# Two-layer modulated transformer with gated feed-forward and recurrent/attention mixing

A Trainium2 kernel in Tile, and a series of changes to it. Each change is traced through the code, then its result is given.

The kernel keeps the token state transposed in `XT` and runs, for each of two layers, a gated feed-forward block, a mixer (`hgrn`, `mlstm`, attention and gated branches) and a second feed-forward block. Weights other than those of the modulation units and the `OFF_GATE` columns of `w_in` arrive by DMA on the sync queue into `raw` tiles and are split into a high and a low F32R part, so that `mm3` and `proj_tok` form each product with three matmuls into PSUM. The columns of `mods` (shift, scale and gate for each sublayer) come from 72 small modulation units; eight run before the first block, and the other 64 are spread over the blocks through the list `fillers` and, for loads made early, the list `ahead`. Large intermediates share the 30 slots of the slab pool, and `Carriers` hands out a fixed set of slabs in rotation inside `mix`. The framework orders all accesses by recorded dependencies and by slots, which go to the tiles of a tag in the order of their first writes.

## The inputs

The reference program's inputs, by name, type and shape:

~~~text
x: float32 [1, 256, 1024]
c: float32 [1, 1024]
ctx: float32 [1, 256, 1024]
c_ctx: float32 [1024]
w_ada: float32 [2, 1024, 9216]
b_ada: float32 [2, 9216]
norm_pre: float32 [2, 3, 1024]
norm_post: float32 [2, 3, 1024]
ffn_w1: float32 [2, 2, 1024, 2816]
ffn_w3: float32 [2, 2, 1024, 2816]
ffn_w2: float32 [2, 2, 2816, 1024]
w_in: float32 [2, 1024, 7184]
att_sink: float32 [2, 8]
ml_conv: float32 [2, 3, 512]
ml_f_bias: float32 [2, 2, 4]
ml_norm: float32 [2, 512]
hg_lb_logits: float32 [2, 256]
hg_norm: float32 [2, 512]
w_branch_att: float32 [2, 512, 1024]
w_branch_ml: float32 [2, 512, 1024]
w_branch_hg: float32 [2, 512, 1024]
w_out: float32 [2, 1024, 1024]
~~~

## The kernel

This version passes the check below. Parts that the changes do not touch are left out, as marked.

~~~python
import numpy as np
import concourse.bacc as bacc
import concourse.bass as bass
import concourse.tile as tile
from concourse import mybir
from concourse.bass_utils import run_bass_kernel_spmd
F32 = mybir.dt.float32
F32R = mybir.dt.float32r
I32 = mybir.dt.int32
U8 = mybir.dt.uint8
AF = mybir.ActivationFunctionType
ALU = mybir.AluOpType
AX = mybir.AxisListType
PSUM = bass.MemoryType.PSUM
D = 1024
KD = 8
LX = 256
LC = 256
T = LC + LX
DFF = 2816
KF = DFF // 128
DEPTH = 2
EPS = 1e-6
GRID_W = 64
ROPE_BASE = 10000.0
OFF_AQ, OFF_AK, OFF_MQ, OFF_MV, OFF_MO = 0, 512, 768, 1280, 1792
OFF_GATE, OFF_HQ, OFF_HF, OFF_HI, OFF_HG, OFF_BR = 2304, 2320, 2576, 3088, 3600, 4112
C_ID, C_SEL, C_M = 0, 128, 130
NCONST = 386
R_MLN, R_HGN, R_CONV = 0, 8, 16
XS = (256, 512, 0)
CS = (0, 256, 1)
NSLAB = 30
NCAR = 17
NRAW, NHI = 3, 4
ACC, BX, MX = 3, 2, 3
FIN = ((11, 1, 10, 1), (4, 0, 8, 0), (4, 0, 12, 1), (0, 0, 0, 0))
MIXB = (8, 4)
def consts():
    cf = np.zeros((128, NCONST), np.float32)
    i = np.arange(128)
    cf[:, C_ID:C_ID + 128] = np.eye(128)
    cf[:, C_M:C_M + 128] = np.where(i[None, :] <= i[:, None], 0.0, -1e30)
    cf[:, C_M + 128:C_M + 256] = np.where(i[None, :] >= i[:, None], 0.0, -1e30)
    for s in range(2):
        cf[:, C_SEL + s] = (i % 32 == s)
    rows = LX // GRID_W
    row = np.repeat(np.arange(rows, dtype=np.float32), GRID_W)
    col = np.tile(np.arange(GRID_W, dtype=np.float32), rows)
    inv = (np.float32(ROPE_BASE) ** (-np.arange(16, dtype=np.float32) / np.float32(16))).astype(np.float32)
    dp = i % 64
    pos = np.where((dp < 32)[:, None], row[None, :], col[None, :]).astype(np.float32)
    ang = (pos * inv[dp % 16][:, None]).astype(np.float32)
    sgn = np.where(dp % 32 < 16, -1.0, 1.0)[:, None]
    cos = np.cos(ang.astype(np.float64)).astype(np.float32)
    sin = (np.sin(ang.astype(np.float64)) * sgn).astype(np.float32)
    rope = np.stack([cos * np.float32(0.125), sin * np.float32(0.125), cos, sin], axis=1).astype(np.float32)
    lv = np.zeros((128, 7, 128), np.float32)
    for n in range(7):
        h = 1 << n
        lv[:, n, :] = (i[:, None] // (2 * h) == i[None, :] // (2 * h)) & (i[:, None] // h != i[None, :] // h)
    return cf, lv, rope
def body(tc, I, out, dbg=None):
    nc = tc.nc
    with tc.tile_pool(name="cst", bufs=1) as cst, \
            tc.tile_pool(name="slab", bufs=NSLAB) as slabp, \
            tc.tile_pool(name="tmp", bufs=4) as tmpp, \
            tc.tile_pool(name="sm", bufs=8) as smp, \
            tc.tile_pool(name="stg", bufs=3) as stg, \
            tc.tile_pool(name="acc", bufs=ACC, space=PSUM) as accp, \
            tc.tile_pool(name="bx", bufs=BX, space=PSUM) as bxp, \
            tc.tile_pool(name="mx", bufs=MX, space=PSUM) as mxp:
        cnt = [0]
        def nm(p):
            cnt[0] += 1
            return f"{p}{cnt[0]}"
        def slab(dt=F32, shape=(128, 2, 512)):
            return slabp.tile(list(shape), dt, name=nm("s"), tag="s")
        def tmp(shape=(128, 512)):
            return tmpp.tile(list(shape), F32, name=nm("t"), tag="t")
        def tmb(shape=(128, 512)):
            return tmpp.tile(list(shape), F32, name=nm("u"), tag="u")
        def small(shape, dt=F32):
            return smp.tile(list(shape), dt, name=nm("m"), tag="m")
        def acc(shape=(128, 512)):
            return accp.tile(list(shape), F32, name=nm("a"), tag="a")
        def bx(shape=(128, 512)):
            return bxp.tile(list(shape), F32, name=nm("b"), tag="b")
        def mx(shape=(128, 512)):
            return mxp.tile(list(shape), F32, name=nm("x"), tag="x")
        def mark(label):
            if dbg is not None:
                dbg.append((label, nc.cur_bb.bb.instructions[-1].name))
        def cap(t, p0, np_, base, dims):
            v = t[p0:p0 + np_]
            return bass.AP(v.tensor, v.offset + base, [list(v.ap[0])] + [list(d) for d in dims])
        mm = nc.tensor.matmul
        V = nc.vector
        S = nc.scalar
        G = nc.gpsimd
        cf = cst.tile([128, C_M], F32, name="cf")
        nc.sync.dma_start(cf, I["cf"][:, 0:C_M])
        idr = cst.tile([128, 128], F32R, name="idr")
        mkr = cst.tile([128, 2, 128], F32R, name="mkr")
        lvm = cst.tile([128, 7, 128], U8, name="lvm")
        ident = cf[:, C_ID:C_ID + 128]
        ones = cst.tile([128, 1], F32, name="ones")
        V.memset(ones, 1.0)
        one1 = ones[:, 0:1]
        XT = cst.tile([128, KD, T], F32, name="XT")
        mods = [cst.tile([128, 72, 2], F32, name=f"mod{l}") for l in range(DEPTH)]
        nsink = cst.tile([128, DEPTH, 8], F32, name="nsink")
        fbias = cst.tile([64, DEPTH], F32, name="fbias")
        sc = cst.tile([128, KD, 32], F32, name="sc")
        lbc = cst.tile([128, 2, 2], F32, name="lbc")
        par = {}
        def rows_to_cols(parts, n, name, dma):
            t = tmp((128, 128))
            for r0, cnt_, src in parts:
                dma(t[r0:r0 + cnt_], src)
            ps = mx((128, n))
            nc.tensor.transpose(ps, t[:n, :], ident[:n, :n])
            c = cst.tile([128, n], F32, name=name)
            V.tensor_copy(c, ps)
            return c
        def setup_cond():
            c = rows_to_cols([(0, 8, I["c"].rearrange("b (k p) -> (b k) p", p=128)),
                              (8, 8, I["c_ctx"].rearrange("(k p) -> k p", p=128))], 16, "cc", nc.sync.dma_start)
            V.memset(sc, 0.0)
            S.activation(sc[:, :, 0:2], c.rearrange("p (s k) -> p k s", s=2), AF.Silu)
            par["b0"] = rows_to_cols([(0, 72, I["b_ada"][0].rearrange("(k p) -> k p", p=128))], 72, "pb0", nc.scalar.dma_start)
            par["pre"] = rows_to_cols([(0, 48, I["norm_pre"].rearrange("l s (k p) -> (l s k) p", p=128))], 48, "ppre",
                                      nc.scalar.dma_start)
        def setup_params():
            q = nc.gpsimd
            dma = q.dma_start
            par["post"] = rows_to_cols([(0, 48, I["norm_post"].rearrange("l s (k p) -> (l s k) p", p=128))], 48, "ppost", dma)
            par["b1"] = rows_to_cols([(0, 72, I["b_ada"][1].rearrange("(k p) -> k p", p=128))], 72, "pb1", dma)
            par["mix"] = rows_to_cols([(0, 8, I["ml_norm"].rearrange("l (k p) -> (l k) p", p=128)),
                                       (8, 8, I["hg_norm"].rearrange("l (k p) -> (l k) p", p=128)),
                                       (16, 24, I["ml_conv"].rearrange("l w (k p) -> (l w k) p", p=128)),
                                       (40, 4, I["hg_lb_logits"].rearrange("l (k p) -> (l k) p", p=128))], 44, "pmix", dma)
            lraw = slab(shape=(128, 7, 128))
            dma(lraw, I["lv"])
            V.tensor_copy(lvm, lraw)
            mraw = tmp((128, 256))
            dma(mraw, I["cf"][:, C_M:NCONST])
            V.tensor_copy(idr, ident)
            V.tensor_copy(mkr, mraw.rearrange("p (a b) -> p a b", a=2))
            for l in range(DEPTH):
                dma(nsink[:, l, :], I["att_sink"][l:l + 1, :].to_broadcast([128, 8]))
            V.tensor_scalar(nsink, nsink, -1.0, None, op0=ALU.mult)
            V.memset(fbias, 0.0)
            for l in range(DEPTH):
                for d in range(2):
                    dma(fbias[32 * d:32 * d + 4, l:l + 1], I["ml_f_bias"][l, d].rearrange("(h o) -> h o", o=1))
            lg = par["mix"][:, 40:44]
            a, b = lg[:, 0:2], lg[:, 2:4]
            m, ea, eb = small((128, 2)), small((128, 2)), small((128, 2))
            V.tensor_tensor(m, a, b, op=ALU.max)
            V.tensor_tensor(ea, a, m, op=ALU.subtract)
            V.tensor_tensor(eb, b, m, op=ALU.subtract)
            S.activation(ea, ea, AF.Exp)
            S.activation(eb, eb, AF.Exp)
            V.tensor_tensor(m, ea, eb, op=ALU.add)
            V.reciprocal(m, m)
            V.tensor_tensor(ea, ea, m, op=ALU.mult)
            V.tensor_tensor(eb, eb, m, op=ALU.mult)
            V.tensor_tensor(eb, ea, eb, op=ALU.add)
            V.tensor_tensor(lbc[:, 0, :], eb, ea, op=ALU.subtract)
            V.tensor_scalar(lbc[:, 1, :], lbc[:, 0, :], -1.0, 1.0, op0=ALU.mult, op1=ALU.add)
        def load_tokens():
            src = [I["ctx"][0, 0:128], I["ctx"][0, 128:256], I["x"][0, 0:128], I["x"][0, 128:256]]
            tiles = []
            for a in src:
                t = slab(shape=(128, 1024))
                nc.sync.dma_start(t, a)
                tiles.append(t)
            for d in range(KD):
                ps = acc()
                for b in range(4):
                    nc.tensor.transpose(ps[:, 128 * b:128 * b + 128], tiles[b][:, 128 * d:128 * d + 128], ident)
                if d % 2:
                    V.tensor_copy(XT[:, d, :], ps)
                else:
                    S.copy(XT[:, d, :], ps)
        def raw_load(src, nk, t=None):
            if t is None:
                t = stg.tile([128, 4, 256], F32, name=nm("raw"), tag="raw", bufs=NRAW)
            nc.sync.dma_start(t[:, :nk], src.rearrange("(k p) c -> p k c", p=128))
            return t
        def unit(src, nk, hold=False, eng=None):
            res = []
            for b in range(0, nk, 4):
                n = min(4, nk - b)
                raw = raw_load(src[128 * b:128 * (b + n)], n)
                if hold:
                    hi, lo = slab(F32R, (128, 4, 256)), slab(F32R, (128, 4, 256))
                else:
                    hi = stg.tile([128, 4, 256], F32R, name=nm("wh"), tag="wh", bufs=NHI)
                    lo = stg.tile([128, 4, 256], F32R, name=nm("wl"), tag="wl", bufs=NHI)
                S.copy(hi[:, :n], raw[:, :n])
                (eng or V).tensor_tensor(lo[:, :n], raw[:, :n], hi[:, :n].bitcast(F32), op=ALU.subtract)
                res += [(hi[:, i], lo[:, i]) for i in range(n)]
            return res
        def mm3(ps, w, c0, h, a, b, first, last):
            n = len(w)
            for i in range(n):
                hi, lo = w[i]
                hi, lo = hi[:, c0:c0 + 128], lo[:, c0:c0 + 128]
                mm(ps, hi, h[i][:, 0, a:b], start=first and i == 0, stop=False)
                mm(ps, hi, h[i][:, 1, a:b], start=False, stop=False)
                mm(ps, lo, h[i][:, 0, a:b], start=False, stop=last and i == n - 1)
        def mod_load(l, u, own):
            return [raw_load(I["w_ada"][l, 512 * i:512 * i + 512, 256 * u:256 * u + 256], 4,
                             slab(shape=(128, 4, 256)) if own else None) for i in range(2)]
        def mod_unit(l, u, own=False):
            raw = mod_load(l, u, own)
            with tc.high_priority():
                mod_mm(l, u, raw, V.tensor_copy)
        def mod_mm(l, u, raw, copy):
            if True:
                bank = mx()
                ps = bank[:, 0:256]
                for k in range(KD):
                    j = 32 * (k % 4)
                    mm(ps[j:j + 32, :], sc[:, k, :], raw[k // 4][:, k % 4, :], start=k < 4, stop=k >= 4, tile_position=(0, j))
                sb = tmp((128, 256))
                copy(sb, ps)
                p2 = bank[:, 256:260].rearrange("p (i s) -> p i s", i=2)
                for i in range(2):
                    mm(p2[:, i, :], sb[:, 128 * i:128 * i + 128], cf[:, C_SEL:C_SEL + 2], start=True, stop=True)
                V.tensor_tensor(mods[l][:, 2 * u:2 * u + 2, :], p2, par[f"b{l}"][:, 2 * u:2 * u + 2, None].to_broadcast([128, 2, 2]),
                                op=ALU.add)
        def gvec(name, r0, n):
            return par[name][:, r0:r0 + n, None].to_broadcast([128, n, 2])
        def pre_cols(l, j, d0, n):
            A = small((128, n, 2))
            V.scalar_tensor_tensor(A, mods[l][:, 24 * j + 8 + d0:24 * j + 8 + d0 + n, :], 1.0, gvec("pre", 8 * (3 * l + j) + d0, n),
                                   op0=ALU.add, op1=ALU.mult)
            return A
        def post_cols(l, j, w):
            g = small((128, 8, 2))
            V.scalar_tensor_tensor(g, mods[l][:, 24 * j + 16:24 * j + 24, :], w, gvec("post", 8 * (3 * l + j), 8),
                                   op0=ALU.mult, op1=ALU.mult)
            return g
        def rsqrt_cols(ps, n, scale):
            t, i1, y, b = small((128, n)), small((128, n), I32), small((128, n)), small((128, n))
            V.tensor_scalar(t, ps, scale, EPS, op0=ALU.mult, op1=ALU.add)
            V.tensor_scalar(i1, t.bitcast(I32), 1, None, op0=ALU.logical_shift_right)
            V.tensor_scalar(y.bitcast(I32), i1, -1.0, float(0x5F3759DF), op0=ALU.mult, op1=ALU.add)
            V.tensor_scalar(t, t, -0.5, None, op0=ALU.mult)
            for _ in range(3):
                V.tensor_tensor(b, y, y, op=ALU.mult)
                V.tensor_tensor(b, b, t, op=ALU.mult)
                V.scalar_tensor_tensor(y, b, 1.5, y, op0=ALU.add, op1=ALU.mult)
            return y
        def row_bcast(y, j0, nb, ps):
            for b in range(nb):
                mm(ps[:, 128 * b:128 * b + 128], y[:, j0 + b:j0 + b + 1].to_broadcast([128, 128]), ident, start=True, stop=True)
        def col_sums(ps, j0, sq, nb, first, last):
            for b in range(nb):
                mm(ps[:, j0 + b:j0 + b + 1], sq[:, 128 * b:128 * b + 128], one1, start=first and b == 0, stop=last and b == nb - 1)
        class Pre:
            def __init__(self, l, j):
                self.l, self.j = l, j
                self.h = [None] * KD
                self.A = None
            def chunk(self, d, A, st, r):
                lo, hi, s = st
                if self.h[d] is None:
                    self.h[d] = slab(F32R)
                h, B = self.h[d], mods[self.l][:, 24 * self.j + d, s:s + 1]
                u = tmp((128, 256))
                V.scalar_tensor_tensor(u, XT[:, d, lo:hi], A[:, s:s + 1], r, op0=ALU.mult, op1=ALU.mult)
                S.activation(h[:, 0, lo:hi], u, AF.Identity, bias=B, scale=1.0)
                V.scalar_tensor_tensor(h[:, 1, lo:hi], u, B, h[:, 0, lo:hi].bitcast(F32), op0=ALU.add, op1=ALU.subtract)
            def run(self, st, r):
                if self.A is None:
                    self.A = pre_cols(self.l, self.j, 0, KD)
                for d in range(KD):
                    self.chunk(d, self.A[:, d, :], st, r)
        def square_sum(dst, a, b, eng):
            S.activation(dst[:, a:b], XT[:, 0, a:b], AF.Square)
            for d in range(1, KD):
                q = tmp()
                S.activation(q[:, a:b], XT[:, d, a:b], AF.Square)
                eng.tensor_tensor(dst[:, a:b], dst[:, a:b], q[:, a:b], op=ALU.add)
        class Post:
            def __init__(self, l, j, w, streams):
                self.mk = (l, j, w)
                self.streams = streams
                self.cs = {}
            def begin(self, y, st):
                self.y = y
                self.aY, self.aG, self.aX, self.SX = st
                a, b = self.streams[0][0], self.streams[-1][1]
                square_sum(self.SX, a, b, G)
                R = smp.tile([128, KD, 2, 3], F32, name=nm("R"), tag="R", bufs=2)
                g = post_cols(*self.mk)
                V.memset(R[:, :, :, 0:1], 1.0)
                V.tensor_copy(R[:, :, :, 2], g)
                V.tensor_tensor(R[:, :, :, 1], g, g, op=ALU.mult)
                self.R = R
            def chunk(self, d, ps, sts):
                R = self.R
                y = self.y(d)
                a, b = sts[0][0], sts[-1][1]
                for lo, hi, s in sts:
                    S.activation(y[:, lo:hi], ps[:, lo:hi], AF.Copy, scale=R[:, d, s, 2:3])
                if d < 6:
                    qy, qg, qx = (self.aY, self.aG, self.aX) if d == 0 else (tmb(), tmp(), tmb())
                    S.activation(qy[:, a:b], ps[:, a:b], AF.Square)
                    for lo, hi, s in sts:
                        S.activation(qg[:, lo:hi], ps[:, lo:hi], AF.Square, scale=R[:, d, s, 2:3])
                    V.tensor_tensor(qx[:, a:b], XT[:, d, a:b], y[:, a:b], op=ALU.mult)
                    if d:
                        for acc_, q, e in ((self.aY, qy, V), (self.aG, qg, G), (self.aX, qx, G)):
                            e.tensor_tensor(acc_[:, a:b], acc_[:, a:b], q[:, a:b], op=ALU.add)
                    return
                for lo, hi, s in sts:
                    qy, qx = tmp((128, 256)), tmb((128, 256))
                    S.activation(qy, ps[:, lo:hi], AF.Square)
                    V.tensor_tensor(qx, ps[:, lo:hi], XT[:, d, lo:hi], op=ALU.mult)
                    if d == 6:
                        cs = self.cs[s] = mx((128, 2, 4))
                        for i, q in ((3, self.SX), (0, self.aY), (1, self.aG), (2, self.aX)):
                            for t in range(2):
                                mm(cs[:, t, i:i + 1], q[:, lo + 128 * t:lo + 128 * t + 128], one1, start=i == 3 and t == 0, stop=False)
                    cs = self.cs[s]
                    for t in range(2):
                        tk = slice(128 * t, 128 * t + 128)
                        mm(cs[:, t, 0:2], qy[:, tk], R[:, d, s, 0:2], start=False, stop=False)
                        mm(cs[:, t, 2:3], qx[:, tk], R[:, d, s, 2:3], start=False, stop=d == 7 and t == 1)
            def finish(self, st, pre):
                lo, hi, s = st
                t = small((128, 2, 4))
                V.tensor_scalar(t, self.cs[s], 1.0 / D, None, op0=ALU.mult)
                y1 = rsqrt_cols(t[:, :, 0], 2, 1.0)
                r = mx((128, 256))
                row_bcast(y1, 0, 2, r)
                if pre is not None:
                    m = small((128, 2))
                    V.tensor_tensor(m, t[:, :, 1], y1, op=ALU.mult)
                    V.scalar_tensor_tensor(m, t[:, :, 2], 2.0, m, op0=ALU.mult, op1=ALU.add)
                    V.tensor_tensor(m, m, y1, op=ALU.mult)
                    V.tensor_tensor(m, m, t[:, :, 3], op=ALU.add)
                    V.tensor_scalar(m, m, 0.0, None, op0=ALU.max)
                    y2 = rsqrt_cols(m, 2, 1.0)
                    r2 = mx((128, 256))
                    row_bcast(y2, 0, 2, r2)
                for d in range(KD):
                    yt = self.y(d)[:, lo:hi]
                    xt = XT[:, d, lo:hi]
                    V.tensor_tensor(yt, yt, r, op=ALU.mult)
                    G.tensor_tensor(xt, xt, yt, op=ALU.add)
                    if pre is not None:
                        if pre.A is None:
                            pre.A = pre_cols(pre.l, pre.j, 0, KD)
                        pre.chunk(d, pre.A[:, d, :], st, r2)
        fillers = []
        ahead = []
        def fill(n=1):
            for _ in range(n):
                if fillers:
                    mod_unit(*fillers.pop(0))
        def preload(n):
            for _ in range(n):
                if fillers:
                    m = fillers.pop(0)
                    ahead.append((*m, mod_load(*m, True)))
        def flush(n):
            for _ in range(n):
                if ahead:
                    mod_mm(*ahead.pop(0), S.copy)
        def passes(accs, h, sts):
            n = len(ahead)
            for i, (lo, hi, _) in enumerate(sts):
                flush(-(-n // len(sts)))
                grp = accs[:ACC]
                for i in range(KD):
                    for ps, w, c0 in grp:
                        mm3(ps[:, lo:hi], w[i:i + 1], c0, h[i:i + 1], lo, hi, i == 0, i == KD - 1)
                for ps, w, c0 in accs[ACC:]:
                    mm3(ps[:, lo:hi], w, c0, h, lo, hi, True, True)
        def ffn(l, f, h, post, streams, pre):
            a, b = streams[0][0], streams[-1][1]
            W1, W3, W2 = I["ffn_w1"][l, f], I["ffn_w3"][l, f], I["ffn_w2"][l, f]
            g = []
            def gate(p1, p3):
                t = tmb()
                S.activation(t[:, a:b], p1[:, a:b], AF.Silu)
                V.tensor_tensor(t[:, a:b], t[:, a:b], p3[:, a:b], op=ALU.mult)
                gt = slab(F32R)
                S.copy(gt[:, 0, a:b], t[:, a:b])
                V.tensor_tensor(gt[:, 1, a:b], t[:, a:b], gt[:, 0, a:b].bitcast(F32), op=ALU.subtract)
                g.append(gt)
            for gi in range(KF // 2):
                cols = slice(256 * gi, 256 * gi + 256)
                if gi == 0:
                    eg = G if FIN[2 * l + f][3] else None
                    u1, u3 = unit(W1[:, cols], KD, eng=eg), unit(W3[:, cols], KD, eng=eg)
                    ps = [acc(), acc(), acc(), acc()]
                    passes([(ps[0], u1, 0), (ps[1], u1, 128), (ps[2], u3, 0), (ps[3], u3, 128)], h, streams)
                else:
                    u1 = unit(W1[:, cols], KD)
                    ps = [acc(), acc()]
                    for c in range(2):
                        mm3(ps[c][:, a:b], u1, 128 * c, h, a, b, True, True)
                    u3 = unit(W3[:, cols], KD)
                    ps += [acc(), acc()]
                    for c in range(2):
                        mm3(ps[2 + c][:, a:b], u3, 128 * c, h, a, b, True, True)
                for c in range(2):
                    gate(ps[c], ps[2 + c])
                if gi < FIN[2 * l + f][0]:
                    fill(1)
            st = [slab(), slab()]
            ys = {}
            def ysl(d):
                if d // 2 not in ys:
                    ys[d // 2] = slab()
                return ys[d // 2][:, d % 2]
            for dg in range(4):
                cols = slice(256 * dg, 256 * dg + 256)
                if dg == 0:
                    post.begin(ysl, [st[i // 2][:, i % 2] for i in range(4)])
                ps = [acc(), acc()]
                groups = [streams] if dg < 3 else [[st] for st in streams]
                for sts in groups:
                    a, b = sts[0][0], sts[-1][1]
                    for k0 in range(0, KF, 8):
                        nk = min(8, KF - k0)
                        u2 = unit(W2[128 * k0:128 * (k0 + nk), cols], nk, eng=G if dg == 3 and sts is groups[-1] else None)
                        for c in range(2):
                            mm3(ps[c][:, a:b], u2, 128 * c, g[k0:k0 + nk], a, b, k0 == 0, k0 + nk == KF)
                    for c in range(2):
                        post.chunk(2 * dg + c, ps[c], sts)
                    if dg == 3:
                        post.finish(sts[0], pre)
                if dg < 3:
                    fill(FIN[2 * l + f][1])
            preload(FIN[2 * l + f][2])
        def proj(Win, col0, n, h, a, b, cb):
            for u in range(n):
                w = unit(Win[:, col0 + 256 * u:col0 + 256 * u + 256], KD)
                for c in range(2):
                    ps = acc()
                    mm3(ps[:, a:b], w, 128 * c, h, a, b, True, True)
                    cb(2 * u + c, ps)
        def proj_tok(Win, col0, h, dst):
            for u in range(2):
                w = unit(Win[:, col0 + 256 * u:col0 + 256 * u + 256], KD)
                for t in range(4):
                    ps = acc((128, 256))
                    tk = slice(128 * t, 128 * t + 128)
                    for k in range(KD):
                        hi, lo = w[k]
                        mm(ps, h[k][:, 0, tk], hi, start=k == 0, stop=False)
                        mm(ps, h[k][:, 0, tk], lo, start=False, stop=False)
                        mm(ps, h[k][:, 1, tk], hi, start=False, stop=k == KD - 1)
                    S.copy(dst[t // 2][:, t % 2, 256 * u:256 * u + 256], ps)
        def split_to(dst, src):
            S.copy(dst[0], src)
            V.tensor_tensor(dst[1], src, dst[0].bitcast(F32), op=ALU.subtract)
        def readout(O, hds, gcol, res, a, b):
            n = (b - a) // 128
            cs = mx((128, 4 * len(hds)))
            for i, hd in enumerate(hds):
                t = tmp()
                S.activation(t[:, a:b], O[i][:, a:b], AF.Square)
                col_sums(cs, n * i, t[:, a:b], n, i == 0, i == len(hds) - 1)
                S.activation(res[hd][:, a:b], O[i][:, a:b], AF.Copy, scale=par["mix"][:, gcol + hd:gcol + hd + 1])
            y = rsqrt_cols(cs[:, :n * len(hds)], n * len(hds), 1.0 / 128)
            for i, hd in enumerate(hds):
                r = mx()
                row_bcast(y, n * i, n, r[:, a:b])
                V.tensor_tensor(res[hd][:, a:b], res[hd][:, a:b], r[:, a:b], op=ALU.mult)
        class Carriers:
            def __init__(self, n):
                self.t = [slab() for _ in range(n)]
                self.f4 = list(range(n))
                self.f2 = []
            def lowest(self):
                self.low = min(getattr(self, 'low', 99), len(self.f4))
            def a4(self):
                i = self.f4.pop(0)
                self.lowest()
                return (self.t[i], i, None)
            def a2(self):
                if not self.f2:
                    i = self.f4.pop(0)
                    self.f2 += [(i, 0), (i, 1)]
                i, k = self.f2.pop(0)
                return (self.t[i][:, k], i, k)
            def free(self, *hs):
                for _, i, k in hs:
                    if k is None:
                        self.f4.append(i)
                    elif (i, 1 - k) in self.f2:
                        self.f2.remove((i, 1 - k))
                        self.f4.append(i)
                    else:
                        self.f2.append((i, k))
        def r32(t):
            return t.bitcast(F32R)
        def mix(l, h, post, need_c, pre):
            streams = [CS, XS] if need_c else [XS]
            a, b = streams[0][0], 512
            st0 = 0 if need_c else 1
            nst = 2 - st0
            Win = I["w_in"][l]
            C = Carriers(NCAR)
            FBh, KSh, QPh, HVh = ([C.a4(), C.a4()] for _ in range(4))
            Fb, KS, QP, HV = ([t[0] for t in x] for x in (FBh, KSh, QPh, HVh))
            def cb_hf(i, ps):
                d, ci = i // 2, i % 2
                f, k = Fb[ci][:, 1 - d, :], KS[ci][:, d, :]
                S.activation(f, ps, AF.Sigmoid)
                S.activation(k, ps, AF.Sigmoid, scale=-1.0)
                if l > 0:
                    lb, om = lbc[:, 0, ci:ci + 1], lbc[:, 1, ci:ci + 1]
                    V.tensor_scalar(f, f, om, lb, op0=ALU.mult, op1=ALU.add)
                    V.tensor_scalar(k, k, om, None, op0=ALU.mult)
            us = [unit(Win[:, OFF_HF + 256 * u:OFF_HF + 256 * u + 256], KD, eng=G) for u in range(2)]
            ps = [acc() for _ in range(4)]
            passes([(ps[i], us[i // 2], 128 * (i % 2)) for i in range(4)], h, [CS, XS])
            for i in range(4):
                cb_hf(i, ps[i])
            hqs = [C.a2(), C.a2()]
            def cb_hq(i, ps):
                t, q = tmb(), hqs[i][0]
                S.activation(t[:, a:b], ps[:, a:b], AF.Sigmoid)
                V.scalar_tensor_tensor(q[:, a:b], ps[:, a:b], 0.125, t[:, a:b], op0=ALU.mult, op1=ALU.mult)
                for d in range(2):
                    V.tensor_tensor(QP[i][:, d, a:b], q[:, a:b], Fb[i][:, d, a:b], op=ALU.mult)
            proj(Win, OFF_HQ, 1, h, a, b, cb_hq)
            proj_tok(Win, OFF_HI, h, HV)
            resh = [C.a4(), C.a4()]
            res_hg = [resh[i // 2][0][:, i % 2] for i in range(4)]
            def hgrn(ci):
# ... lines 542 to 544 left out
                A, ACX = [Ah[0][0], Ah[1][0]], Ah[2][0]
                kch = [C.a2(), C.a2()]
                tot = Fb[ci]
                def level(kt, qap, n):
                    for e in range(2):
                        ps = (bx if e else mx)((128, 4, 128))
                        for bk in range(2 * st0, 4):
                            mm(ps[:, bk, :], kt[64 * e:64 * e + 64, 128 * bk:128 * bk + 128], qap(e, bk), start=True, stop=True)
                        src = ps.rearrange("p (s k) c -> p s k c", s=2)[:, st0:2]
                        dst = cap(A[e], 0, 128, 512 * st0, [[512, nst], [384, 2], [1, 128]])
                        if n is None:
                            S.copy(dst, src)
                        else:
                            V.copy_predicated(dst, lvm[:, n, None, None, :].to_broadcast([128, nst, 2, 128]), src)
                kd = kch[1][0]
                G.tensor_tensor(kd[:, a:b], ks[:, 0, a:b], ks[:, 1, a:b], op=ALU.add)
                level(kd, lambda e, bk: q[64 * e:64 * e + 64, 128 * bk:128 * bk + 128], None)
                for n in range(9):
# ... lines 563 to 587 left out
                    if n < 8:
# ... lines 589 to 598 left out
                        t2 = smp.tile([128, 2, nb // 2], F32, name=nm("tot"), tag=f"tot{n}", bufs=2 if n > 2 else 1) if n else tmp((128, 2, 256))
# ... lines 600 to 602 left out
                O = []
# ... lines 604 to 618 left out
            MQ, MK = MQh[0], MKh[0]
            for ci in range(2):
                mark(f"hgrn{l}")
                O = hgrn(ci)
# ... lines 623 to 645 left out
            MV = [t[0] for t in MVh]
# ... lines 647 to 675 left out
            o32b = ones[32:64, 0:1].to_broadcast([32, 256])
            def scans(dst, src, op1):
                V.tensor_tensor_scan(dst[0:32], o32, src[0:32], 0.0, ALU.mult, op1)
                V.tensor_tensor_scan(dst[32:64, 255::-1], o32b, src[32:64, 255::-1], 0.0, ALU.mult, op1)
                V.tensor_tensor_scan(dst[32:64, 511:255:-1], o32b, src[32:64, 511:255:-1], dst[32:64, 0:1], ALU.mult, op1)
# ... lines 681 to 692 left out
            mcol = smp.tile([128, 2, 4, 2, 4], F32, name=nm("mcol"), tag="mcol", bufs=1)
# ... lines 694 to 699 left out
            RNG = {2: ((0, 384), (0, 512)), 3: ((0, 512), (128, 512)), 0: ((0, 128), (0, 256)), 1: ((0, 256), (128, 256))}
            DIAG = {2: 0, 3: 384, 0: 0, 1: 128}
            POS = (2, 0, 1, 3)
            BKS = (2, 3) + ((0, 1) if need_c else ())
# ... lines 704 to 785 left out
            for hd in range(4):
                mark(f"mlstm{l}")
                O = mlstm(hd)
                readout([O], [hd], R_MLN + 4 * l, res_ml, a, b)
            C.free(MQh, MKh, *MVh)
            Y = [t[0] for t in Yh]
# ... lines 792 to 794 left out
                def put(i, v):
                    rs[i] = slab(F32R)
                    split_to((rs[i][:, 0, a:b], rs[i][:, 1, a:b]), v)
# ... lines 798 to 801 left out
                    def cb_gate(i, ps):
                        t = tmb()
                        S.activation(t[:, a:b], ps[:, a:b], AF.Sigmoid)
                        if silu:
                            V.tensor_tensor(t[:, a:b], t[:, a:b], ps[:, a:b], op=ALU.mult)
                        V.tensor_tensor(t[:, a:b], t[:, a:b], res[i][:, a:b], op=ALU.mult)
                        put(i, t[:, a:b])
# ... lines 809 to 811 left out
                    def cb_br(i, ps):
                        S.activation(sg[i][:, a:b], ps[:, a:b], AF.Sigmoid)
# ... lines 814 to 833 left out
            AQ, AKK = [t[0] for t in AQh], AKh[0]
            AV = AVh[0].rearrange("p (b c) -> p b c", b=4)
            rtab = rth[0].rearrange("p a (b c) -> p (a b) c", b=2)
            nc.sync.dma_start(rtab, I["rope"])
            def rope(dst, ps, lo, n):
                x, t = tmb((128, 256)), tmb((128, 256))
                cs_, sn_ = rtab[:, 2 * n, :], rtab[:, 2 * n + 1, :]
                S.copy(x, ps[:, 256:512])
                V.stream_shuffle(t, x, [(i + 16) % 32 for i in range(32)])
                V.tensor_tensor(x, x, cs_, op=ALU.mult)
                V.tensor_tensor(t, t, sn_, op=ALU.mult)
                V.tensor_tensor(dst[:, 256:512], x, t, op=ALU.add)
                if lo == 0:
                    S.activation(dst[:, 0:256], ps[:, 0:256], AF.Copy, scale=0.125 if n == 0 else 1.0)
# ... lines 848 to 866 left out
            def attention(j):
                o = mx()
                for e in range(2):
# ... lines 870 to 905 left out
                    for bk in range(b0, 4):
                        t = pr[bk]
                        V.tensor_scalar(t, t, rs[:, bk:bk + 1], None, op0=ALU.mult)
                        n = 4 if bk >= 2 else 2
                        pt = mx((128, n, 128))
                        for s in range(n):
                            nc.tensor.transpose(pt[:, s, :], t[:, 128 * s:128 * s + 128], ident)
                        S.copy((PTx if bk >= 2 else PTc)[:, :, 128 * (bk % 2):128 * (bk % 2) + 128], pt)
                    gc = slice(64 * g, 64 * g + 64)
                    tp = (0, 64 * e)
                    if need_c:
                        for s in range(2):
                            mm(o[p0, 0:256], AV[:, s, gc], PTc[:, s, :], start=s == 0, stop=s == 1, tile_position=tp)
                    for s in range(4):
                        mm(o[p0, 256:512], AV[:, s, gc], PTx[:, s, :], start=s == 0, stop=s == 3, tile_position=tp)
                    C.free(*ph, *pth)
                S.copy(res_at[j][:, a:b], o[:, a:b])
            mark(f"att{l}")
            for j in range(4):
                attention(j)
            C.free(*AQh, AKh, AVh)
            mark(f"GBml{l}")
            gate_branch(1, 1, OFF_MO, False, res_ml, resm, "w_branch_ml")
            mark(f"GBat{l}")
            gate_branch(2, 0, None, False, res_at, resa, "w_branch_att")
            mark(f"wout{l}")
            sth = [C.a4(), C.a4()]
            post.begin(lambda d: Y[d // 2][:, d % 2], [sth[i // 2][0][:, i % 2] for i in range(4)])
            ws = []
            for dg in range(4):
                ws.append(unit(I["w_out"][l][:, 256 * dg:256 * dg + 256], KD, dg > 0 and need_c))
                if dg == 0 or not need_c:
                    for c in range(2):
                        ps = acc()
                        mm3(ps[:, a:b], ws[dg], 128 * c, yh, a, b, True, True)
                        post.chunk(2 * dg + c, ps, streams)
            for st in streams:
                if need_c:
                    for dg in range(1, 4):
                        for c in range(2):
                            ps = acc()
                            mm3(ps[:, st[0]:st[1]], ws[dg], 128 * c, yh, st[0], st[1], True, True)
                            post.chunk(2 * dg + c, ps, [st])
                post.finish(st, pre)
            preload(MIXB[l])
        mark("setup")
        setup_cond()
        load_tokens()
        both = [CS, XS]
        pre = Pre(0, 0)
        sx = tmb()
        square_sum(sx, 0, 512, V)
        cs0 = mx((128, 4))
        col_sums(cs0, 0, sx, 4, True, True)
        y0 = rsqrt_cols(cs0, 4, 1.0 / D)
        rr0 = mx()
        row_bcast(y0, 0, 4, rr0)
        mark("mod0")
        for u in range(4):
            mod_unit(0, u, True)
            mod_unit(0, 4 + u, True)
            A = pre_cols(0, 0, 2 * u, 2)
            for i in range(2):
                for st in both:
                    pre.chunk(2 * u + i, A[:, i, :], st, rr0[:, st[0]:st[1]])
        setup_params()
        fillers += [(0, u) for u in range(8, 36)]
        fillers += [(1, u) for u in range(36)]
        for l in range(DEPTH):
            last = l == DEPTH - 1
            sts = [XS] if last else both
            mark(f"F0_{l}")
            pm = Pre(l, 1)
            ffn(l, 0, pre.h, Post(l, 0, 0.5, both), both, pm)
            mark(f"hgproj{l}")
            pf = Pre(l, 2)
            mix(l, pm.h, Post(l, 1, 1.0, sts), not last, pf)
            mark(f"F1_{l}")
            pre = Pre(l + 1, 0) if not last else None
            ffn(l, 1, pf.h, Post(l, 2, 0.5, sts), sts, pre)
        for t in range(2):
            o = slab(shape=(128, 1024))
            for g in range(2):
                ps = mx()
                for d in range(4):
                    nc.tensor.transpose(ps[:, 128 * d:128 * d + 128], XT[:, 4 * g + d, 256 + 128 * t:384 + 128 * t], ident)
                V.tensor_copy(o[:, 512 * g:512 * g + 512], ps)
            nc.sync.dma_start(out[0, 128 * t:128 * t + 128], o)
def kernel(**inputs):
    arrays = {k: np.asarray(v) for k, v in inputs.items()}
    arrays["cf"], arrays["lv"], arrays["rope"] = consts()
    nc = bacc.Bacc("TRN2", target_bir_lowering=False, num_devices=1)
    io = {k: nc.dram_tensor(f"in_{k}_dram", v.shape, mybir.dt.from_np(v.dtype), kind="ExternalInput").ap() for k, v in arrays.items()}
    out = nc.dram_tensor("out_0_dram", (1, LX, D), F32, kind="ExternalOutput").ap()
    with tile.TileContext(nc) as tc:
        body(tc, io, out)
    r = run_bass_kernel_spmd(nc, [{f"in_{k}_dram": v for k, v in arrays.items()}], core_ids=[0])
    return np.asarray(r.results[0]["out_0_dram"]).reshape(1, LX, D)
~~~

## The check

Each version is built for the chip and then run in the instruction-level simulator with its race detector on. The run must end, and the outputs must be finite and agree with the reference within bounds. A version can fail by a data race (a PSUM bank conflict among them), a semaphore race, a deadlock, NaN or inf, wrong values, a read of memory that it has not written, or a refusal by the build. The simulator fills memory that was never written with NaN and refuses most reads of bytes that still belong to an earlier tile. Tile gives a tile its slot at its first write; tiles of one tag take their slots in the order in which the code first writes them, while other ready work may be reordered; a deadlock over slots is found when the kernel is built.

## Change 1, to the kernel above

~~~diff
--- before.py
+++ after.py
@@ -35,7 +35,7 @@
 NRAW, NHI = 3, 4
 ACC, BX, MX = 3, 2, 3
 FIN = ((11, 1, 10, 1), (4, 0, 8, 0), (4, 0, 12, 1), (0, 0, 0, 0))
-MIXB = (8, 4)
+MIXB = ((0, 8), (4, 0))
 def consts():
     cf = np.zeros((128, NCONST), np.float32)
     i = np.arange(128)
@@ -932,6 +932,7 @@
             sth = [C.a4(), C.a4()]
             post.begin(lambda d: Y[d // 2][:, d % 2], [sth[i // 2][0][:, i % 2] for i in range(4)])
             ws = []
+            preload(MIXB[l][0])
             for dg in range(4):
                 ws.append(unit(I["w_out"][l][:, 256 * dg:256 * dg + 256], KD, dg > 0 and need_c))
                 if dg == 0 or not need_c:
@@ -947,7 +948,7 @@
                             mm3(ps[:, st[0]:st[1]], ws[dg], 128 * c, yh, st[0], st[1], True, True)
                             post.chunk(2 * dg + c, ps, [st])
                 post.finish(st, pre)
-            preload(MIXB[l])
+            preload(MIXB[l][1])
         mark("setup")
         setup_cond()
         load_tokens()
~~~

The change makes each MIXB entry a pair, calling preload with the first number before the w_out loop in mix and with the second after it, so the last layer's four loads come earlier. Two things are to be checked: whether the NSLAB slots suffice for those slabs beside yh, the live carriers and pre.h, and whether each mods column is written before post_cols or pre_cols reads it.

`mod_load(*m, True)` takes two slabs per unit, so `preload(4)` in layer 1 takes eight. `need_c` is false there, so `unit` gets `hold` false and the w_out weights use `wh` and `wl`. At that call the slabs still to be read are the eight yh operands that `mm3` indexes, four behind `Y` and two in `sth`: 14, or 22 with the preload. `post.finish` then first writes the eight slabs of pre.h. Even with yh still held, 22 + 8 = 30, which is `NSLAB`. Layer 0's pair (0, 8) keeps its one effective call after the streams.

Of the 64 fillers, 60 are popped earlier: 24 in F0_0, 8 in the first mix, 12 in F1_0 and 16 in F0_1. The remaining units (1, 32) to (1, 35) write columns 64 to 71. The second mix itself reads units 20 to 31, flushed in its own `passes`. In F1_1, `passes` calls `flush(4)` at the first gate group. `post.begin`, whose `post_cols` reads columns 64:72, comes later at `dg == 0` and waits for those writes.

Verdict: it passes the check.

Result: the version passed the check.

## Change 2, to the kernel above

~~~diff
--- before.py
+++ after.py
@@ -31,11 +31,9 @@
 XS = (256, 512, 0)
 CS = (0, 256, 1)
 NSLAB = 30
-NCAR = 17
+NCAR = 18
 NRAW, NHI = 3, 4
 ACC, BX, MX = 3, 2, 3
-FIN = ((11, 1, 10, 1), (4, 0, 8, 0), (4, 0, 12, 1), (0, 0, 0, 0))
-MIXB = (8, 4)
 def consts():
     cf = np.zeros((128, NCONST), np.float32)
     i = np.arange(128)
@@ -189,7 +187,7 @@
                 t = stg.tile([128, 4, 256], F32, name=nm("raw"), tag="raw", bufs=NRAW)
             nc.sync.dma_start(t[:, :nk], src.rearrange("(k p) c -> p k c", p=128))
             return t
-        def unit(src, nk, hold=False, eng=None):
+        def unit(src, nk, hold=False):
             res = []
             for b in range(0, nk, 4):
                 n = min(4, nk - b)
@@ -200,7 +198,7 @@
                     hi = stg.tile([128, 4, 256], F32R, name=nm("wh"), tag="wh", bufs=NHI)
                     lo = stg.tile([128, 4, 256], F32R, name=nm("wl"), tag="wl", bufs=NHI)
                 S.copy(hi[:, :n], raw[:, :n])
-                (eng or V).tensor_tensor(lo[:, :n], raw[:, :n], hi[:, :n].bitcast(F32), op=ALU.subtract)
+                V.tensor_tensor(lo[:, :n], raw[:, :n], hi[:, :n].bitcast(F32), op=ALU.subtract)
                 res += [(hi[:, i], lo[:, i]) for i in range(n)]
             return res
         def mm3(ps, w, c0, h, a, b, first, last):
@@ -359,24 +357,12 @@
                             pre.A = pre_cols(pre.l, pre.j, 0, KD)
                         pre.chunk(d, pre.A[:, d, :], st, r2)
         fillers = []
-        ahead = []
         def fill(n=1):
             for _ in range(n):
                 if fillers:
-                    mod_unit(*fillers.pop(0))
-        def preload(n):
-            for _ in range(n):
-                if fillers:
-                    m = fillers.pop(0)
-                    ahead.append((*m, mod_load(*m, True)))
-        def flush(n):
-            for _ in range(n):
-                if ahead:
-                    mod_mm(*ahead.pop(0), S.copy)
+                    fillers.pop(0)()
         def passes(accs, h, sts):
-            n = len(ahead)
-            for i, (lo, hi, _) in enumerate(sts):
-                flush(-(-n // len(sts)))
+            for lo, hi, _ in sts:
                 grp = accs[:ACC]
                 for i in range(KD):
                     for ps, w, c0 in grp:
@@ -398,8 +384,7 @@
             for gi in range(KF // 2):
                 cols = slice(256 * gi, 256 * gi + 256)
                 if gi == 0:
-                    eg = G if FIN[2 * l + f][3] else None
-                    u1, u3 = unit(W1[:, cols], KD, eng=eg), unit(W3[:, cols], KD, eng=eg)
+                    u1, u3 = unit(W1[:, cols], KD), unit(W3[:, cols], KD)
                     ps = [acc(), acc(), acc(), acc()]
                     passes([(ps[0], u1, 0), (ps[1], u1, 128), (ps[2], u3, 0), (ps[3], u3, 128)], h, streams)
                 else:
@@ -413,8 +398,7 @@
                         mm3(ps[2 + c][:, a:b], u3, 128 * c, h, a, b, True, True)
                 for c in range(2):
                     gate(ps[c], ps[2 + c])
-                if gi < FIN[2 * l + f][0]:
-                    fill(1)
+                fill(2)
             st = [slab(), slab()]
             ys = {}
             def ysl(d):
@@ -431,16 +415,14 @@
                     a, b = sts[0][0], sts[-1][1]
                     for k0 in range(0, KF, 8):
                         nk = min(8, KF - k0)
-                        u2 = unit(W2[128 * k0:128 * (k0 + nk), cols], nk, eng=G if dg == 3 and sts is groups[-1] else None)
+                        u2 = unit(W2[128 * k0:128 * (k0 + nk), cols], nk)
                         for c in range(2):
                             mm3(ps[c][:, a:b], u2, 128 * c, g[k0:k0 + nk], a, b, k0 == 0, k0 + nk == KF)
                     for c in range(2):
                         post.chunk(2 * dg + c, ps[c], sts)
                     if dg == 3:
                         post.finish(sts[0], pre)
-                if dg < 3:
-                    fill(FIN[2 * l + f][1])
-            preload(FIN[2 * l + f][2])
+                fill(2)
         def proj(Win, col0, n, h, a, b, cb):
             for u in range(n):
                 w = unit(Win[:, col0 + 256 * u:col0 + 256 * u + 256], KD)
@@ -522,7 +504,7 @@
                     lb, om = lbc[:, 0, ci:ci + 1], lbc[:, 1, ci:ci + 1]
                     V.tensor_scalar(f, f, om, lb, op0=ALU.mult, op1=ALU.add)
                     V.tensor_scalar(k, k, om, None, op0=ALU.mult)
-            us = [unit(Win[:, OFF_HF + 256 * u:OFF_HF + 256 * u + 256], KD, eng=G) for u in range(2)]
+            us = [unit(Win[:, OFF_HF + 256 * u:OFF_HF + 256 * u + 256], KD) for u in range(2)]
             ps = [acc() for _ in range(4)]
             passes([(ps[i], us[i // 2], 128 * (i % 2)) for i in range(4)], h, [CS, XS])
             for i in range(4):
@@ -947,7 +929,6 @@
                             mm3(ps[:, st[0]:st[1]], ws[dg], 128 * c, yh, st[0], st[1], True, True)
                             post.chunk(2 * dg + c, ps, [st])
                 post.finish(st, pre)
-            preload(MIXB[l])
         mark("setup")
         setup_cond()
         load_tokens()
@@ -962,15 +943,15 @@
         row_bcast(y0, 0, 4, rr0)
         mark("mod0")
         for u in range(4):
-            mod_unit(0, u, True)
-            mod_unit(0, 4 + u, True)
+            mod_unit(0, u)
+            mod_unit(0, 4 + u)
             A = pre_cols(0, 0, 2 * u, 2)
             for i in range(2):
                 for st in both:
                     pre.chunk(2 * u + i, A[:, i, :], st, rr0[:, st[0]:st[1]])
         setup_params()
-        fillers += [(0, u) for u in range(8, 36)]
-        fillers += [(1, u) for u in range(36)]
+        fillers += [(lambda u=u: mod_unit(0, u)) for u in range(8, 36)]
+        fillers += [(lambda u=u: mod_unit(1, u)) for u in range(36)]
         for l in range(DEPTH):
             last = l == DEPTH - 1
             sts = [XS] if last else both
~~~

The change removes FIN, MIXB, preload, flush and the eng argument, makes fillers closures drained by fill(2) in ffn, loads all modulation weights through the raw tag, and sets NCAR to 18. Two things are to be checked: whether every mods column is written before pre_cols, chunk or post_cols reads it, and whether the NSLAB slots cover 18 carriers beside the other live slabs in mix.

Each `ffn` pops up to 22 closures in its 11 gate groups and up to 8 in its `dg` loop; `lambda u=u` fixes each index. Setup writes layer 0 units 0 to 7. F0_0 pops units 8 to 29 before `post.begin` reads units 8 to 11, then 30 to 35 before the `finish` at `dg == 3` reads 12 to 19. Two layer 1 units follow. F1_0 pops layer 1 units 2 to 31, of which 2 to 29 come ahead of its reads of units 0 to 7 in `finish`. F0_1 pops the last four in its first two gate groups. 30 + 30 + 4 = 64, and each column is written before its first reader.

Modulation weights now use `raw`, so no preloaded slab is alive in `mix`. Where a gate branch fills rs, the slabs are eight of pm.h, at most 18 carriers and four rs: 30 of `NSLAB = 30`. From the w_out part on, printed lines touch only the six carriers behind `Y` and `sth`. The eighteenth carrier therefore takes no slot from yh, the held ws slabs or pre.h there. Even if the last branch fills yh while it still holds pm.h and rs, those six carriers make 8 + 8 + 4 + 6 = 26.

Verdict: it passes the check.

Result: the version passed the check.

## Change 3, on top of change 2

~~~diff
--- before.py
+++ after.py
@@ -209,27 +209,19 @@
                 mm(ps, hi, h[i][:, 0, a:b], start=first and i == 0, stop=False)
                 mm(ps, hi, h[i][:, 1, a:b], start=False, stop=False)
                 mm(ps, lo, h[i][:, 0, a:b], start=False, stop=last and i == n - 1)
-        def mod_load(l, u, own):
-            return [raw_load(I["w_ada"][l, 512 * i:512 * i + 512, 256 * u:256 * u + 256], 4,
-                             slab(shape=(128, 4, 256)) if own else None) for i in range(2)]
-        def mod_unit(l, u, own=False):
-            raw = mod_load(l, u, own)
-            with tc.high_priority():
-                mod_mm(l, u, raw, V.tensor_copy)
-        def mod_mm(l, u, raw, copy):
-            if True:
-                bank = mx()
-                ps = bank[:, 0:256]
-                for k in range(KD):
-                    j = 32 * (k % 4)
-                    mm(ps[j:j + 32, :], sc[:, k, :], raw[k // 4][:, k % 4, :], start=k < 4, stop=k >= 4, tile_position=(0, j))
-                sb = tmp((128, 256))
-                copy(sb, ps)
-                p2 = bank[:, 256:260].rearrange("p (i s) -> p i s", i=2)
-                for i in range(2):
-                    mm(p2[:, i, :], sb[:, 128 * i:128 * i + 128], cf[:, C_SEL:C_SEL + 2], start=True, stop=True)
-                V.tensor_tensor(mods[l][:, 2 * u:2 * u + 2, :], p2, par[f"b{l}"][:, 2 * u:2 * u + 2, None].to_broadcast([128, 2, 2]),
-                                op=ALU.add)
+        def mod_unit(l, u):
+            raw = [raw_load(I["w_ada"][l, 512 * i:512 * i + 512, 256 * u:256 * u + 256], 4) for i in range(2)]
+            ps = mx((128, 256))
+            for k in range(KD):
+                j = 32 * (k % 4)
+                mm(ps[j:j + 32, :], sc[:, k, :], raw[k // 4][:, k % 4, :], start=k < 4, stop=k >= 4, tile_position=(0, j))
+            sb = tmp((128, 256))
+            V.tensor_copy(sb, ps)
+            p2 = mx((128, 2, 2))
+            for i in range(2):
+                mm(p2[:, i, :], sb[:, 128 * i:128 * i + 128], cf[:, C_SEL:C_SEL + 2], start=True, stop=True)
+            V.tensor_tensor(mods[l][:, 2 * u:2 * u + 2, :], p2, par[f"b{l}"][:, 2 * u:2 * u + 2, None].to_broadcast([128, 2, 2]),
+                            op=ALU.add)
         def gvec(name, r0, n):
             return par[name][:, r0:r0 + n, None].to_broadcast([128, n, 2])
         def pre_cols(l, j, d0, n):
@@ -351,7 +343,7 @@
                     yt = self.y(d)[:, lo:hi]
                     xt = XT[:, d, lo:hi]
                     V.tensor_tensor(yt, yt, r, op=ALU.mult)
-                    G.tensor_tensor(xt, xt, yt, op=ALU.add)
+                    V.tensor_tensor(xt, xt, yt, op=ALU.add)
                     if pre is not None:
                         if pre.A is None:
                             pre.A = pre_cols(pre.l, pre.j, 0, KD)
~~~

The change folds mod_load and mod_mm into mod_unit, drops high_priority, gives ps and p2 separate mx tiles, and moves the XT addition in Post.finish from G to V. Two things are to be checked: whether the MX slots can always serve ps and p2 beside the other open mx tiles, and whether every reader of XT is ordered after the addition now on V.

In `mod_unit`, `ps` is last read by `V.tensor_copy(sb, ps)`, and the first write of `p2` is a matmul that reads `sb`. `p2` ends with the `V.tensor_tensor` into `mods`. One unit therefore holds at most two mx slots. During setup `rr0` is open as well, which makes three of `MX = 3`. In `ffn` the gate loop uses acc tiles only, `self.cs[s]` is first written at `d == 6`, inside the `dg == 3` pass, and the `fill(2)` after that pass follows both `finish` calls. Tiles of the tag are first written in code order, so any holder met there has only earlier instructions left, and the slots come back.

The addition updates `XT[:, d, lo:hi]` in place with the same fp32 operands. Its readers are `pre.chunk` and the `qx` products on V, `square_sum` on S and the final transposes, all later in the code on the same tile. The Trainium skill's VectorE page says that a DRAIN does not make a same-engine read after write safe; the framework records that dependency too and sets the wait.

Verdict: it passes the check.

Result: the version passed the check.

## Change 4, to the kernel above

~~~diff
--- before.py
+++ after.py
@@ -413,8 +413,7 @@
                         mm3(ps[2 + c][:, a:b], u3, 128 * c, h, a, b, True, True)
                 for c in range(2):
                     gate(ps[c], ps[2 + c])
-                if gi < FIN[2 * l + f][0]:
-                    fill(1)
+                fill(2)
             st = [slab(), slab()]
             ys = {}
             def ysl(d):
@@ -431,7 +430,7 @@
                     a, b = sts[0][0], sts[-1][1]
                     for k0 in range(0, KF, 8):
                         nk = min(8, KF - k0)
-                        u2 = unit(W2[128 * k0:128 * (k0 + nk), cols], nk, eng=G if dg == 3 and sts is groups[-1] else None)
+                        u2 = unit(W2[128 * k0:128 * (k0 + nk), cols], nk)
                         for c in range(2):
                             mm3(ps[c][:, a:b], u2, 128 * c, g[k0:k0 + nk], a, b, k0 == 0, k0 + nk == KF)
                     for c in range(2):
~~~

The change replaces the FIN-limited fill(1) after each gate group in ffn with an unconditional fill(2), and moves the last w2 group's lo subtraction from G to V. Two things are to be checked: whether the new split of fillers between fill and preload writes every mods column before its first reader, and whether two mod_unit calls per group can obtain their raw, mx and tmp slots without a circular wait.

The 64 fillers leave the list in order. F0_0 pops 22 in its gate groups, (0, 8) to (0, 29), and three in `dg` 0 to 2, up to (0, 32). Units 8 to 19, which its `post.begin` and `finish` read, and 20 to 31, which the first mix reads, are thus written in time. Its `preload(10)` takes (0, 33) to (1, 6), flushed five and five in the first mix's `passes`. That mix's `preload(8)` takes (1, 7) to (1, 14), flushed in F1_0's first gate group. F1_0 then fills the remaining 21, (1, 15) to (1, 35). Layer 0 gates 32 to 35 are written before F1_0's `post.begin`, and layer 1 units 0 to 7 before its `finish`; every later reader finds all columns written.

A `mod_unit` from `fill` holds two of `NRAW = 3` raw slots, one mx tile with `p2` in the same bank, and one `sb` of tag `t`. Apart from the modulation units the gate loop opens no mx tile, and `gate` uses tag `u`. In code order the first unit's tiles have no reader left when the second unit starts, and first writes keep that order under `high_priority`, so no circle forms. The lo subtraction on V needs no other slot.

Verdict: it passes the check.

Result: the version passed the check.

## Change 5, on top of change 1

~~~diff
--- before.py
+++ after.py
@@ -35,7 +35,7 @@
 NRAW, NHI = 3, 4
 ACC, BX, MX = 3, 2, 3
 FIN = ((11, 1, 10, 1), (4, 0, 8, 0), (4, 0, 12, 1), (0, 0, 0, 0))
-MIXB = ((0, 8), (4, 0))
+MIXB = ((4, 4), (4, 0))
 def consts():
     cf = np.zeros((128, NCONST), np.float32)
     i = np.arange(128)
~~~

The change sets the first MIXB pair to (4, 4), so layer 0 preloads four modulation units before the w_out loop and four after it. Two things are to be checked: whether flush still writes layer 0's remaining mods columns before F1_0 reads them, and whether the NSLAB slots cover eight preloaded slabs together with the held ws slabs, yh and the carriers behind Y and sth.

In layer 0 the two calls pop (0, 32) to (0, 35) and then (1, 0) to (1, 3) into `ahead`. F1_0's `passes` flushes four and four in that order, ahead of `post_cols` on columns 64:72. The order of the modulation units holds.

The first call takes eight slabs before the loop. yh holds eight, `Y` four and `sth` two. With `need_c` true, each `unit` for `dg` 1 to 3 holds four slabs, a hi and a lo for two halves. After `dg` 1 and 2 the count is 8 + 8 + 6 + 8 = 30, and the `S.copy` into the first hi slab of `dg` 3 needs a 31st.

No holder can let go. yh, `ws[1]` and `ws[2]` are read again by the XS matmuls. Their acc tiles come in code order behind those of the CS matmuls with `ws[3]`, the very weights that wait. `sth` lasts until the XS chunk at `d == 6`, and `Y` until the XS `finish`. The preloaded slabs are read in `mod_mm`, whose mx tile comes behind the `r` of the CS `finish`, which also needs the `ws[3]` products. The circle is closed and the build stops.

Verdict: it deadlocks.

Result: the version deadlocked.

~~~text
DeadlockException: Deadlock detected!
Tile R2116_13550 (needed by I-13553, InstMemset from kernel.py::301) is waiting for a slot of tag 'R' of pool 'sm' (bufs=2); all of that tag's slots are held by R1258_7948, R1661_10538.
Tile s1292_8076 (needed by I-8078, InstTensorCopy from kernel.py::202) is waiting for a slot of tag 's' of pool 'slab' (bufs=30); all of that tag's slots are held by s1197_7581, s1199_7599, s1214_7689, s1216_7707, s1231_7797, s1233_7815, s1248_7905, s1250_7923, s1260_7954, s1261_7956, s1262_7958, s1263_7960, s1264_7962, s1265_7964, s1266_7966, s1267_7968, s1280_8052, s1281_8053, s1283_8058, s1284_8059, s1286_8064, s1287_8065, s1289_8070, s1290_8071, s587_3583, s588_3584, s589_3585, s590_3586, s592_3588, s601_3597.
[cut]
~~~

## Change 6, on top of change 3

~~~diff
--- before.py
+++ after.py
@@ -31,7 +31,7 @@
 XS = (256, 512, 0)
 CS = (0, 256, 1)
 NSLAB = 30
-NCAR = 18
+NCAR = 19
 NRAW, NHI = 3, 4
 ACC, BX, MX = 3, 2, 3
 def consts():
~~~

The change raises NCAR from 18 to 19, so Carriers in mix draws one more tile from the slab pool. Two things are to be checked: whether the NSLAB slots hold 19 carriers together with pm.h, the rs slabs and yh until earlier slabs are released, and whether the longer f4 rotation still gives each a4 and a2 caller a carrier whose previous contents are no longer needed.

`f4` is popped at the front and `free` appends at the back, so unused carriers go first. FBh, KSh, QPh and HVh take 8, `hqs` 1 and `resh` 2. MQh and MKh come before the two `hgrn` calls, which take three for `Ah` and one for `kch` each; MVh is drawn as well. All 19 have been written by the time the branch on `res_hg` runs. The rotation continues through `ph`, `pth` and `sth`, so each is accessed again. The eight slabs of pm.h are mix's `h`, which the OFF_MO gate of the later `gate_branch(1, 1, OFF_MO, ...)` still multiplies. 8 + 19 = 27 leaves three slots.

`put` creates four slabs, `rs[0]` to `rs[3]`. The first three fill the pool, and the `S.copy(dst[0], src)` in `split_to` waits for a slot for `rs[3]`. The first three are operands of the same branch product as `rs[3]`, so they stay held. The carriers and `h` are needed by attention and the later branches, behind this one in the tags' order. No slab is released, and the build finds a deadlock.

At the second place, a carrier already in use is handed out again only after `free`, and reuse is ordered on the same tile.

Verdict: it deadlocks.

Result: the version deadlocked.

~~~text
DeadlockException: Deadlock detected!
Tile R2254_13912 (needed by I-13915, InstMemset from kernel.py::291) is waiting for a slot of tag 'R' of pool 'sm' (bufs=2); all of that tag's slots are held by R1322_8096, R1787_10888.
Tile s977_5992 (needed by I-5993, InstTensorCopy from kernel.py::438) is waiting for a slot of tag 's' of pool 'slab' (bufs=30); all of that tag's slots are held by s600_3486, s602_3493, s604_3500, s606_3507, s608_3514, s610_3521, s612_3528, s614_3535, s669_3869, s670_3870, s671_3871, s672_3872, s673_3873, s674_3874, s675_3875, s676_3876, s677_3877, s678_3878, s679_3879, s680_3880, s681_3881, s682_3882, s683_3883, s684_3884, s685_3885, s686_3886, s687_3887, s962_5884, s965_5916, s974_5960.
[cut]
~~~

## Change 7, on top of change 1

~~~diff
--- before.py
+++ after.py
@@ -932,7 +932,6 @@
             sth = [C.a4(), C.a4()]
             post.begin(lambda d: Y[d // 2][:, d % 2], [sth[i // 2][0][:, i % 2] for i in range(4)])
             ws = []
-            preload(MIXB[l][0])
             for dg in range(4):
                 ws.append(unit(I["w_out"][l][:, 256 * dg:256 * dg + 256], KD, dg > 0 and need_c))
                 if dg == 0 or not need_c:
~~~

The change deletes the preload(MIXB[l][0]) call before the w_out loop in mix, leaving only preload(MIXB[l][1]) after the streams. Two things are to be checked: whether the slabs preloaded in layer 0 are still flushed in order by the following passes, and whether every entry of fillers is consumed so that mods[1] is fully written before post_cols reads it in F1_1.

In layer 0 the deleted call was `preload(0)`, which popped nothing. `preload(MIXB[l][1])` still loads eight units after the streams, (0, 32) to (1, 3), and F1_0's `passes` flushes them four and four in order. The flushing of what is preloaded holds.

`fillers` starts with 28 + 36 = 64 entries. F0_0 takes 11 + 3 by `fill` and 10 by `preload`, the first mix 8, F1_0 4 + 8 and F0_1 4 + 12: 60 in all. In the second mix the pair is (4, 0), and only its second number is still used, so `preload(0)` pops nothing. F1_1 has the FIN entry (0, 0, 0, 0), and its `flush` finds `ahead` empty.

The entries (1, 32) to (1, 35) therefore stay in `fillers`. They alone write columns 64 to 71 of `mods[1]`. F1_1's `post.begin` at `dg == 0` calls `post_cols` with l = 1 and j = 2, which reads `mods[l][:, 24 * j + 16:24 * j + 24, :]`, columns 64:72, never written.

Verdict: it reads memory that it has not written, or goes out of bounds.

Result: the version read memory that it had not written, or went out of bounds.

~~~text
RuntimeError: Attempt to read data for sbuf tensor mod1_88 (id: 13) accessed memory that's uninitialized
~~~
